# A change to a kernel

A Trainium2 kernel in raw Bass. Each change is traced through the code before it is run; then its result is given, and at the end why.

## The inputs

From the reference program:

~~~python
D_MODEL = 1024
BATCH = 1
SEQ = 256
DEPTH = 2
GRID_W = 64
NA_HEADS = 8
NA_HEAD_DIM = 64
NA_WIDTH = NA_HEADS * NA_HEAD_DIM
NA_KR_MAX = 8
NA_KW = 16
HY_WIDTH = 512
HY_SHORT = 3
HY_POS_BANDS = 16
HY_POS_DIM = 1 + 2 * HY_POS_BANDS
HY_FFN_HIDDEN = 64
HY_DECAY_TARGET = 1e-2
HY_FAST_PCT = 0.3
HY_SLOW_PCT = 1.5
HY_FILTER_SCALE = 0.03
N_BRANCHES = 2
IN_WIDTH = 3 * NA_WIDTH + 3 * HY_WIDTH + N_BRANCHES * D_MODEL
PEER_HEADS = 8
PEER_NKEYS = 128
PEER_N = PEER_NKEYS * PEER_NKEYS
PEER_DKEY = 256
PEER_TOPK = 16
PEER_CHUNK = 128
EPS = 1e-6
kernel_name = "hybrid_na_hyena_peer_encoder"
_drawn_inputs = setup_inputs
def setup_inputs(seed: int = 0) -> dict:
    key = jax.random.key(seed)
    ks = iter(jax.random.split(key, 32))
    def nrm(shape, scale):
        return jax.random.normal(next(ks), shape, jnp.float32) * scale
    return {
        "x": nrm((BATCH, SEQ, D_MODEL), 1.0),
        "norm1_g": 1.0 + nrm((DEPTH, D_MODEL), 0.02),
        "w_in": nrm((DEPTH, D_MODEL, IN_WIDTH), D_MODEL ** -0.5),
        "gate_b": nrm((DEPTH, N_BRANCHES, D_MODEL), 0.02),
        "na_q_g": 1.0 + nrm((DEPTH, NA_HEAD_DIM), 0.02),
        "na_k_g": 1.0 + nrm((DEPTH, NA_HEAD_DIM), 0.02),
        "na_rpb": nrm((DEPTH, NA_HEADS, 2 * NA_KR_MAX - 1, 2 * NA_KW - 1), 0.02),
        "hy_conv_w": nrm((DEPTH, HY_SHORT, 3 * HY_WIDTH), HY_SHORT ** -0.5),
        "hy_conv_b": nrm((DEPTH, 3 * HY_WIDTH), 0.02),
        "hy_w1": nrm((DEPTH, HY_POS_DIM, HY_FFN_HIDDEN), HY_POS_DIM ** -0.5),
        "hy_b1": nrm((DEPTH, HY_FFN_HIDDEN), 0.02),
        "hy_freq": 1.0 + nrm((DEPTH, HY_FFN_HIDDEN), 0.02),
        "hy_w2": nrm((DEPTH, HY_FFN_HIDDEN, HY_FFN_HIDDEN), HY_FFN_HIDDEN ** -0.5),
        "hy_b2": nrm((DEPTH, HY_FFN_HIDDEN), 0.02),
        "hy_w3": nrm((DEPTH, HY_FFN_HIDDEN, 2 * HY_WIDTH), HY_FILTER_SCALE * HY_FFN_HIDDEN ** -0.5),
        "hy_bias": nrm((DEPTH, HY_WIDTH), 1.0),
        "w_up_na": nrm((DEPTH, NA_WIDTH, D_MODEL), NA_WIDTH ** -0.5),
        "w_up_hy": nrm((DEPTH, HY_WIDTH, D_MODEL), HY_WIDTH ** -0.5),
        "w_out": nrm((DEPTH, D_MODEL, D_MODEL), D_MODEL ** -0.5),
        "norm2_g": 1.0 + nrm((DEPTH, D_MODEL), 0.02),
        "peer_wq": nrm((DEPTH, D_MODEL, PEER_HEADS * PEER_DKEY), D_MODEL ** -0.5),
        "peer_subkeys": nrm((DEPTH, PEER_HEADS, 2, PEER_NKEYS, PEER_DKEY // 2), (PEER_DKEY // 2) ** -0.5),
        "peer_u": nrm((DEPTH, PEER_N, D_MODEL), D_MODEL ** -0.5),
        "peer_v": nrm((DEPTH, PEER_N, D_MODEL), D_MODEL ** -0.5),
    }
def setup_inputs(seed=0):
    import zlib
    import numpy as np
    out = dict(_drawn_inputs(seed))
    spreads = {}
    factors = {'gate_b': 8.0,
     'na_q_g': 8.0,
     'na_k_g': 8.0,
     'na_rpb': 8.0,
     'hy_b1': 8.0,
     'hy_freq': 8.0,
     'hy_b2': 8.0,
     'norm2_g': 8.0,
     'peer_wq': 2.918,
     'peer_subkeys': 2.918,
     'peer_u': 3.248,
     'peer_v': 2.905}
    for name, (base, spread) in spreads.items():
        noise = np.random.default_rng([zlib.crc32(name.encode()), seed]).standard_normal(out[name].shape)
        drawn = base * np.exp(spread * noise) if base else spread * noise
        out[name] = __import__('jax').numpy.asarray(drawn.astype(out[name].dtype))
    for name, factor in factors.items():
        out[name] = (out[name] * factor).astype(out[name].dtype)
    return out
~~~

## The kernel

This version passes the check below. Parts that the changes do not touch are left out, as marked.

~~~python
import math
from contextlib import ExitStack
import numpy as np
import concourse.bass as bass
from concourse import mybir
from concourse.alu_op_type import AluOpType as ALU
P = 128
D = 1024
S = 256
DEPTH = 2
GRID_W = 64
ROWS = S // GRID_W
NH = 8
HD = 64
KR_MAX = 8
KW = 16
HW = 512
BANDS = 16
POS = 1 + 2 * BANDS
FFN = 64
PH = 8
NK = 128
TOPK = 16
EPS = 1e-6
KT = D // P
TT = S // P
RING = 4
HT = D // 2
T_QK, T_V, T_HY, T_GATE = 0, 8, 12, 24
T_UP, T_OUT, T_WQ, T_U = 40, 48, 56, 72
T_VT = T_U + NK
TILES = T_VT + NK
# ... lines 33 to 41 left out
TOK = 4
# ... lines 43 to 45 left out
C_G1, C_G2, C_GB, C_QG, C_KG, C_CW, C_CB = 0, 8, 16, 32, 33, 34, 70
N_COLS = 82
QUAD = P // 4
# ... lines 49 to 56 left out
VECTOR_HEAD = 8
# ... lines 58 to 63 left out
TABLE_SCALE = 2.0 ** 12
EXPERT_SCALE = 2.0 ** 8
ROW_SCALE = 2.0 ** 6
PRODUCT_SCALE = ROW_SCALE * TABLE_SCALE
MAGIC = 1.5 * 2.0 ** 23
TWO_PI_HI = 6.28125
# ... lines 70 to 76 stand in the diff
    return sum(not made_by_vector(t) for t in range(tile + 1))
class Signal:
    def __init__(self, sem, per_layer):
        self.sem, self.per_layer = sem, per_layer
    def at(self, layer, count):
        return layer * self.per_layer + count
def encoder_kernel(nc, x_in, stream, subkeys, cols, ffn_cols, w1_in, w2_in, w3_in, skip_in, rpb_in,
                   pos_in, dft_in, decay_in, spread_in, mask_in, mats_in, iota_in, out):
    ctx = ExitStack()
    with ctx:
# ... lines 87 to 90 left out
        def sig(name, per_layer):
            return Signal(sem(name), per_layer)
# ... lines 93 to 103 left out
        iota = sb("iota", [P, P])
        iota_k = sb("iota_k", [P, TOPK])
        eps_col = sb("eps_col", [P, 1])
        iota_t = sb("iota_t", [P, NK, 2], FP16)
        cols_sb = sb("cols_sb", [P, DEPTH, N_COLS])
        half_gate_b = sb("half_gate_b", [P, DEPTH, 16])
# ... lines 110 to 118 left out
        bank = [ctx.enter_context(nc.psum_tensor(f"bank{i}", [P, 512], F32)) for i in range(8)]
        identity, mean_all, by_head = mats[:, 0, :], mats[:, 1, :], mats[:, 2, :]
        experts = arena[:, :].rearrange("p (j t) -> p j t", t=S)
        def part(kb, *dims, dt=F32):
            n = int(np.prod(dims))
            v = arena[:, int(kb * 256):int(kb * 256) + n]
            if dt != F32:
                v = v.bitcast(dt)
            names = "abcd"[:len(dims)]
            if len(dims) > 1:
                sizes = {c: d for c, d in zip(names[1:], dims[1:])}
                v = v.rearrange(f"p ({' '.join(names)}) -> p {' '.join(names)}", **sizes)
            return v
# ... lines 132 to 135 left out
        raw_hi = [None, halves("raw_hi1", 49), halves("raw_hi2", 8)]
        raw_lo = [None, halves("raw_lo1", 24), halves("raw_lo2", 16)]
# ... lines 138 to 145 left out
        v_tok = part(32, TT, HW)
        prod = part(36, TT, 2, HW)
# ... lines 148 to 154 stand in the diff
        w2 = part(73.25, FFN)
        ffn_col = part(73.5, 4)
# ... lines 157 to 162 stand in the diff
        probs_T = part(101, 2, TT, S)
        dft = part(105, 4, TT, P)
# ... lines 165 to 167 left out
        pos = part(118, TT, P)
# ... lines 169 to 191 left out
        expd = part(127, TT, PH * TOPK)
        slots = norm_tmp[:, :, :].rearrange("p a b -> p (a b)").rearrange("p (t c s) -> p t c s", t=TT, c=3)
        keys_ps = bank[4][:, 0:NK]
        iota_ps = bank[4][:, NK:NK + TOPK]
        index_ps = bank[4][:, S:2 * S].rearrange("p (h s k) -> p h s k", s=2, k=TOPK)
        second_ps = bank[5][:, 0:PH * TOPK].rearrange("p (h k) -> p h k", k=TOPK)
# ... lines 198 to 203 stand in the diff
        attn_ps = [bank[7][:, 0:S]] * (NH // 2 - 1) + [bank[2][:, S:2 * S]]
        delta = [bank[2], bank[3], bank[4], bank[5]]
# ... lines 206 to 217 left out
        iota_in_sbuf = sem("iota_in_sbuf")
        mats_loaded = sem("mats_loaded")
        x_loaded = [sem(f"x_loaded{b}") for b in range(KT // 2)]
        net_in = sig("net_in", 16 * 4)
# ... lines 222 to 236 left out
        tile_done = sig("tile_done", TILES)
# ... lines 238 to 241 left out
        gate_bias_ready = sem("gate_bias_ready")
# ... lines 243 to 249 left out
        h_made = sig("h_made", KT)
        h_hi_ready = sig("h_hi_ready", KT)
        h_ready = sig("h_ready", KT)
        ffn_done = sig("ffn_done", 2)
        arg_ready = sig("arg_ready", 2)
        sin_done = sig("sin_done", 2)
        tile_copied = sig("tile_copied", 36)
        q2_ready = sig("q2_ready", 2 * PH)
        v_ready = sig("v_ready", 2)
# ... lines 259 to 262 left out
        v_scale_ready = sig("v_scale_ready", 1)
# ... lines 264 to 274 left out
        probs_ready = sig("probs_ready", NH)
        pT_done = sig("pT_done", NH)
        pT_ready = sig("pT_ready", NH)
        pv_done = sig("pv_done", NH // 2)
# ... lines 279 to 316 left out
        dve_chain = sem("dve_chain")
# ... lines 318 to 323 left out
        def _(sp):
# ... lines 325 to 327 left out
            def refill(l, i, group, slot):
                tile = (group - 1) * RING + slot
                if group:
                    low_wait(sp, l, i, tile)
                else:
                    low_wait(sp, l - 1, i, TILES + tile)
                load(i * RING + (l * TILES + group * RING + slot), slot)
            def layer_loads(l):
                at = slice(l, l + 1)
                def small(signal, dst, src):
                    sp.dma_start(dst, src).then_inc(signal.sem, 16)
                def offsets(r):
                    qt, p0 = r // 2, (r % 2) * GRID_W
                    small(tables_in, bias[p0:p0 + GRID_W, qt, :, :].rearrange("c h s -> c (h s)"),
                          rpb_in[at, r, :, :, :, :].rearrange("a c h k n -> (a c) (h k n)"))
                if l:
                    sp.wait_ge(x_summed.sem, x_summed.at(l - 1, 1))
# ... lines 345 to 359 left out
                for slot in range(RING):
                    refill(l, 0, 2, slot)
                    if slot == 0:
                        small(table_in, dft, dft_in)
                    elif slot == 2:
                        small(tables_in, mask, mask_in)
                for r in range(ROWS):
                    for slot in (2 * (r % 2), 2 * (r % 2) + 1):
# ... lines 368 to 376 stand in the diff
            def load_x(b):
                two = slice(2 * b, 2 * b + 2)
                sp.dma_start(xT[:, two, :], x_in[:, two, :]).then_inc(x_loaded[b], 16)
            def load_half(tile, half):
                columns = slice(half * HT, (half + 1) * HT)
                sp.dma_start(ring[:, tile, columns], stream[tile:tile + 1, :, columns].rearrange("a p n -> (a p) n")
# ... lines 383 to 392 left out
            sp.dma_start(mats[:, :, :], mats_in).then_inc(mats_loaded, 16)
            load(3, 3)
            sp.dma_start(iota[:, :], iota_in).then_inc(iota_in_sbuf, 16)
# ... lines 396 to 400 left out
            def store(n, b, tokens):
                two = slice(2 * b, 2 * b + 2)
                sp.wait_ge(x_summed.sem, x_summed.at(DEPTH - 1, n))
                sp.dma_start(out[:, two, tokens], xT[:, two, tokens]).then_inc(stored, 16)
# ... lines 405 to 409 left out
            sp.wait_ge(stored, 16 * 6)
        @block.gpsimd
        def _(pool):
            def pool_low(l, i, tile):
                slot = tile % RING
                pool.wait_ge(ring_scaled.sem, ring_scaled.at(l, i * RING + scaled_by_scalar(tile)))
                pool.tensor_tensor(w_lo[:, slot, :], ring[:, slot, :], w_hi[:, slot, :], ALU.subtract
                                   ).then_inc(low_by_pool.sem, 1)
            def head_bias(l, h):
                if h == 0:
                    pool.wait_ge(tables_in.sem, tables_in.at(l, tables_in.per_layer))
                pool.tensor_tensor(bias[:, :, h, :], bias[:, :, h, :],
# ... lines 422 to 428 stand in the diff
                    for s in range(RING):
                        pool_low(l, i, T_U + s)
# ... lines 431 to 440 left out
        def _(act):
            steps = [0]
            def high_wait(l, i, tile):
                slot = ring_full[tile % RING]
                act.wait_ge(slot.sem, slot.at(l, i * 16 + 16 * (tile // RING + 1)))
                if tile >= RING:
                    act.wait_ge(tile_done.sem, tile_done.at(l, i * RING + (tile + 1 - RING)))
                elif l:
                    act.wait_ge(tile_done.sem, tile_done.at(l - 1, TILES + tile + 1 - RING))
            def high_part(l, i, tile):
                high_wait(l, i, tile)
                slot = tile % RING
                nc.scalar.activation(w_hi[:, slot, :], ring[:, slot, :], ACT.Copy, scale=TABLE_SCALE
                                     ).then_inc(hi_ready.sem, 1)
            def scale_tile(tile):
                slot = tile % RING
# ... lines 457 to 467 left out
            act.dma_start(cols_sb[:, :, :], cols).then_inc(cols_in, 16)
            def act_layer(l):
                n_split = [0]
                col = cols_sb[:, l, :]
# ... lines 472 to 476 left out
                def link(ins):
                    steps[0] += 1
                    ins.then_inc(act_chain, 1)
                    act.wait_ge(act_chain, steps[0])
# ... lines 481 to 486 left out
                def split_behind(tile):
                    assert n_split[0] == tile + RING
                    split_next()
# ... lines 490 to 559 left out
                for m in range(8):
# ... lines 561 to 564 left out
                    nc.scalar.activation(qk_sq[:, m, :], bank[m % 4][:, 0:S], ACT.Square, scale=1.0 / PRODUCT_SCALE
                                         ).then_inc(tile_copied.sem, 1)
                    split_behind(T_QK + m)
                    if 4 <= m <= 6:
                        norm_high(1, ((0,), (1, 2), (3,))[m - 4])
                def hyena_in(n):
                    if l == 0 and n == 0:
# ... lines 572 to 620 stand in the diff
                            link(last)
                    last.then_inc(exp_done.sem, 1)
                def keep_even(ri):
                    act.wait_ge(zf_done.sem, zf_done.at(l, 2 * ri + 1))
                    nc.scalar.activation(z_even[:, ri, :], bank[4 + 2 * ri][:, :], ACT.Copy
                                         ).then_inc(z_even_kept.sem, 1)
                load_table(ACT.Exp)
                hyena_in(10)
                head_exp(0)
                hyena_in(11)
                head_exp(1)
                if l == 0:
# ... lines 633 to 641 stand in the diff
                        keep_even(0)
                    gate(2 * h + 1)
                    if h % 2 and h + 2 < NH:
                        head_exp(h + 2)
                    if h == NH - 2:
# ... lines 647 to 651 left out
                def merged_high(m):
                    act.wait_ge(merged_sum.sem, merged_sum.at(l, m + 1))
                    dst = act_hi[:, m, :] if m < 4 else merged_hi[:, m - 4, :]
                    nc.scalar.activation(dst, bank[m % 4][:, S:2 * S], ACT.Copy, scale=1.0 / TABLE_SCALE
                                         ).then_inc(merged_hi_ready.sem, 1)
                def mixed_high(ct):
                    act.wait_ge(mixed_made.sem, mixed_made.at(l, ct + 1))
                    nc.scalar.activation(act_hi[:, 4 + ct, :].rearrange("p (t e) -> p e t", e=TT),
                                         bank[4 + ct][:, 0:S].rearrange("p (e t) -> p e t", e=TT), ACT.Copy,
                                         scale=ROW_SCALE).then_inc(mixed_hi_ready.sem, 1)
# ... lines 662 to 689 left out
                for n in range(8):
                    tt, g = n // 4, n % 4
                    act.wait_ge(score_done.sem, score_done.at(l, n + 1))
                    nc.scalar.activation(s_all[:, tt, g * 512:(g + 1) * 512], bank[4 + g][:, :], ACT.Copy,
                                         scale=1.0 / PRODUCT_SCALE).then_inc(score_copied.sem, 1)
# ... lines 695 to 770 left out
        def _(dve):
# ... lines 772 to 775 left out
            def low_part(l, i, tile):
                slot = tile % RING
                dve.wait_ge(hi_ready.sem, hi_ready.at(l, i * RING + (tile + 1)))
                V.scalar_tensor_tensor(w_lo[:, slot, :], ring[:, slot, :], TABLE_SCALE, w_hi[:, slot, :],
                                       ALU.mult, ALU.subtract).then_inc(low_by_vector.sem, 1)
# ... lines 781 to 789 left out
            def dve_layer(l):
                col = cols_sb[:, min(l, DEPTH - 1), :]
                def link(ins):
                    count[0] += 1
                    ins.then_inc(dve_chain, 1)
                    dve.wait_ge(dve_chain, count[0])
# ... lines 796 to 818 left out
                def make_h(n, b):
                    gain = (C_G1, C_G2)[n - 1]
                    if b >= 2:
                        dve.wait_ge(h_ready.sem, h_ready.at(l, (n - 1) * (KT // 2) + b - 1))
# ... lines 823 to 826 left out
                    ins.then_inc(h_made.sem, 1)
                def h_low(n, b):
                    dve.wait_ge(h_hi_ready.sem, h_hi_ready.at(l, (n - 1) * (KT // 2) + b + 1))
                    two = slice(2 * b, 2 * b + 2)
                    V.tensor_tensor(act_lo[:, two, :].rearrange("p a t -> p (a t)"), h_ps[b % 2][:, :],
                                    act_hi[:, two, :].rearrange("p a t -> p (a t)"),
                                    ALU.subtract).then_inc(h_ready.sem, 1)
                def normalised(n, between):
                    make_h(n, 0)
                    make_h(n, 1)
                    between(0)
                    h_low(n, 0)
                    make_h(n, 2)
                    between(1)
                    h_low(n, 1)
                    make_h(n, 3)
                    between(2)
                    h_low(n, 2)
                    between(3)
                    h_low(n, 3)
                def attention_parts(p):
                    dve.wait_ge(pv_done.sem, pv_done.at(l, p + 1))
                    link(V.tensor_scalar(attn_hi[:, p, :], attn_ps[p], 1.0 / TABLE_SCALE, None, ALU.mult))
                    V.scalar_tensor_tensor(attn_lo[:, p, :], attn_ps[p], 1.0 / TABLE_SCALE, attn_hi[:, p, :],
# ... lines 851 to 863 stand in the diff
                    V.tensor_scalar(v_out[:, 1, :], bank[5][:, :], 1.0 / (EXPERT_SCALE * TABLE_SCALE), None, ALU.mult
                                    ).then_inc(sum_by_dve.sem, 1)
                def x_pair(b):
                    return xT[:, 2 * b:2 * b + 2, :].rearrange("p a t -> p (a t)")
                def add_delta(b, dst):
                    dve.wait_ge(delta_done.sem, delta_done.at(l - 1, b + 1))
                    V.tensor_tensor(dst, delta[b][:, :], x_pair(b), ALU.add).then_inc(x_summed.sem, 1)
# ... lines 871 to 875 left out
                if l == DEPTH:
# ... lines 877 to 879 left out
                    for tt in range(TT):
                        for b in (2, 3):
# ... lines 882 to 885 left out
                            dst = xT[:, 2 * b:2 * b + 2, tt * P:(tt + 1) * P]
                            V.tensor_tensor(dst, last_turned(tt, b), dst, ALU.add).then_inc(x_summed.sem, 1)
# ... lines 888 to 917 left out
                for tile in range(RING, VECTOR_HEAD - 1):
                    low_part(l, 0, tile)
                inverse_rms(1)
                low_part(l, 0, VECTOR_HEAD - 1)
                link(V.reciprocal(v_rms[:, 1, :], v_rms[:, 0, :]))
                link(V.scalar_tensor_tensor(v_tmp_ps, v_ms_ps, EPS, v_rms[:, 1, :], ALU.add, ALU.mult))
# ... lines 924 to 933 stand in the diff
                                           ALU.mult, ALU.add).then_inc(taps_added.sem, 1)
                def normalise_qk(n):
                    dve.wait_ge(spread_done.sem, spread_done.at(l, n + 1))
                    gain = C_QG if n < 2 else C_KG
                    V.scalar_tensor_tensor(qk_n[:, 2 * n:2 * n + 2, :].rearrange("p a t -> p (a t)"),
# ... lines 939 to 952 stand in the diff
                                ).then_inc(qk_var_ready.sem, 1)
                dve.wait_ge(qk_root.sem, qk_root.at(l, 1))
# ... lines 955 to 969 stand in the diff
                                ).then_inc(dft_lo_ready.sem, 1)
                conv(2)
                conv(3)
# ... lines 973 to 987 left out
                conv(5)
                for ri in range(2):
                    dve.wait_ge(even_kept.sem, even_kept.at(l, ri + 1))
                    dve.wait_ge(spec_done.sem, spec_done.at(l, 2 * ri + 2))
                    even, odd = even_part[:, ri, :], bank[5 + 2 * ri][:, :]
# ... lines 993 to 998 stand in the diff
                    link(V.scalar_tensor_tensor(scores[:, h % 2, :, :],
                                                bank[4 + h % 2][:, :].rearrange("p (a t) -> p a t", a=TT),
                                                HD ** -0.5, bias[:, :, h, :], ALU.mult, ALU.add))
                    V.tensor_reduce(soft[:, h % 2, 0, :], scores[:, h % 2, :, :], AX, ALU.max, negate=True
# ... lines 1003 to 1041 stand in the diff
                    first, second = bank[4 + 2 * ri][:, :], bank[5 + 2 * ri][:, :]
                    link(V.tensor_tensor(first, z_even[:, ri, :], second, ALU.add))
# ... lines 1044 to 1068 left out
                def up_product(m):
                    if m % 2:
                        dve.wait_ge(tile_done.sem, tile_done.at(l, T_UP + m // 2 + 1))
                    else:
                        dve.wait_ge(up_half.sem, up_half.at(l, m // 2 + 1))
                def gated_attention(m):
                    up_product(m)
                    V.scalar_tensor_tensor(merged[:, m, :], gates[:, m, :], 1.0, bank[m % 4][:, 0:S],
                                           ALU.add, ALU.mult).then_inc(up_used.sem, 1)
# ... lines 1078 to 1301 left out
        def _(pe):
            T = nc.tensor
            def pe_layer(l):
# ... lines 1305 to 1320 left out
                def contract(out_, i, tile, wait=None, parts=(act_hi, act_lo)):
                    hi, lo = parts
                    high_ready(i, tile)
                    for k in range(KT):
                        if wait is not None:
                            wait(k)
                        for moving in (hi, lo):
                            T.matmul(out_, weights(w_hi, tile, k), moving[:, k, :], start=(k == 0 and moving is hi),
                                     stop=False, skip_group_check=True)
                    parts_ready(i, tile)
                    for k in range(KT):
                        ins = T.matmul(out_, weights(w_lo, tile, k), hi[:, k, :], start=False, stop=(k == KT - 1),
                                       skip_group_check=True)
                    return ins
                def trunk_part(n):
                    def wait(k):
                        pe.wait_ge(raw_ready.sem, raw_ready.at(l, (n - 1) * KT + k + 1))
                    return wait
# ... lines 1339 to 1347 stand in the diff
                        if l:
                            pe.wait_ge(x_kept.sem, x_kept.at(l - 1, 4))
                        for tt in range(TT):
                            T.matmul(v_ms_ps[:, tt:tt + 1], norm_tmp[:, 1, tt * P:(tt + 1) * P],
# ... lines 1352 to 1356 left out
                def spread_scales():
                    for i in range(2):
                        for j in range(4):
                            rows = slice(j * QUAD, (j + 1) * QUAD)
# ... lines 1361 to 1364 left out
                def first_parts(tile, half, high):
                    if l or half:
                        (high_ready if high else parts_ready)(0, tile)
                    else:
                        pe.wait_ge((head_hi if high else head_lo)[tile], 1)
# ... lines 1370 to 1380 left out
                def first_second_halves():
# ... lines 1382 to 1400 left out
                    for tile in range(HEAD):
                        for k in ks[2:]:
                            ins = row_parts(tile, w_hi, raw_lo[1], k, raw_ready)
                        ins.then_inc(tile_done.sem, 1)
                def first_low_rows(tile, half):
# ... lines 1406 to 1409 left out
                    if half:
                        ins.then_inc(tile_done.sem, 1)
# ... lines 1412 to 1430 left out
                for m in range(HEAD, 8):
                    if m < 4 and l:
                        pe.wait_ge(x_kept.sem, x_kept.at(l - 1, m - 1))
# ... lines 1434 to 1481 stand in the diff
                for n in range(4):
                    sd, e = n // TT, n % TT
# ... lines 1484 to 1490 stand in the diff
                    T.matmul(out_, dft_lo[:, ri, e, :], hi, start=False, stop=False)
                    return T.matmul(out_, dft_hi[:, ri, e, :], lo, start=False, stop=True)
# ... lines 1493 to 1497 left out
                def head_pair(p):
                    if p:
                        pe.wait_ge(scores_ready.sem, scores_ready.at(l, 2 * p))
                    for qt in range(TT):
                        for j in range(2):
                            rows = slice(j * HD, (j + 1) * HD)
                            ins = T.matmul(bank[4 + j][:, qt * S:(qt + 1) * S], qk_n[rows, p, qt * P:(qt + 1) * P],
# ... lines 1505 to 1515 stand in the diff
                    pe.wait_ge(z_ready.sem, z_ready.at(l, 1))
                    pe.wait_ge(scores_ready.sem, scores_ready.at(l, NH))
                    for tt in range(TT):
                        for ct in range(4):
                            ins = T.transpose(bank[4 + tt][:, ct * P:(ct + 1) * P],
# ... lines 1521 to 1526 left out
                for h in range(NH):
                    project(T_GATE + 2 * h, 20 + 2 * h)
                    pe.wait_ge(probs_ready.sem, probs_ready.at(l, h + 1))
                    if h:
                        pe.wait_ge(pT_ready.sem, pT_ready.at(l, h))
# ... lines 1532 to 1535 left out
                    ins.then_inc(pT_done.sem, 1)
# ... lines 1537 to 1541 left out
                    pe.wait_ge(pT_ready.sem, pT_ready.at(l, h + 1))
# ... lines 1543 to 1556 left out
                def up(n, wait=None):
                    for j in (0, 1):
# ... lines 1559 to 1564 left out
                        for k in range(4):
                            if wait is not None:
                                wait(k)
                            first, parts = (0, (attn_hi, attn_lo)) if n < 4 else (4, (act_hi, act_lo))
# ... lines 1569 to 1760 left out
    pos = np.concatenate([t, np.cos(f * w), -np.sin(f * w)], axis=-1).astype(f32)
# ... lines 1762 to 1783 left out
    iota = np.tile(np.arange(P, dtype=f32), (P, 1))
# ... lines 1785 to 1842 left out
~~~

## The check

Each version is built for the chip and then run in the instruction-level simulator with its race detector on. The run must end, and the outputs must be finite and agree with the reference within bounds. A version can fail by a data race, a semaphore race, a deadlock, NaN or inf, wrong values, a read of memory that it has not written, or a refusal by the build. The simulator fills memory that was never written with NaN and refuses most reads of bytes that still belong to an earlier tile. The race detector takes semaphore waits and drains, with what follows from them, as order. Queue order serves between TensorE's matmuls and transposes, except in the row-tile case below; on another engine it does not order a compute instruction's write after an earlier compute instruction's read, whatever the distance. It also counts as data races, when nothing orders them, two engines on one PSUM bank and 32-partition quadrant, reads included; two matmuls from different row tiles of one tiling mode into one bank and quadrant; and two Pool instructions in which different Q7 cores both read or both write the same 16 partitions, the cores being counted from each operand's start partition. A wait on an engine's compute instruction covers its earlier compute instructions. Most reads of SBUF or PSUM bytes last written under another tensor's name are refused, padding included.

## Change 1, to the kernel above

~~~diff
--- before.py
+++ after.py
@@ -70,7 +70,7 @@
 TWO_PI_LO = 2.0 * math.pi - TWO_PI_HI
 PI_BELOW = 3.1415925
 def made_by_vector(tile):
-    return tile < VECTOR_HEAD or tile >= T_VT
+    return tile < VECTOR_HEAD or tile >= T_VT or (T_GATE <= tile < T_UP and tile % 2 == 1)
 def lows_by_engine(tile):
     return sum(made_by_vector(t) == made_by_vector(tile) for t in range(tile + 1))
 def scaled_by_scalar(tile):
@@ -148,7 +148,7 @@
         z_even = part(44, 2, HW)
         u = part(49, 12, S)
         gates = part(61, 16, S)
-        h1, h2, arg, turns = part(61, P), part(62, P), part(63, P), part(64, P)
+        h1, h2, arg = part(61, P), part(62, P), part(63, P)
         w3 = part(65, 2, HW)
         w3_sd = part(69, 2, HW)
         w1 = part(73, FFN)
@@ -157,6 +157,7 @@
         bias = part(77, TT, NH, S)
         scores = part(93, 2, TT, S)
         probs = part(97, 2, TT, S)
+        exp_ps = [bank[n][:, S:2 * S] for n in range(4)]
         qk_tmp = part(93, 3, S)
         spread = part(97, 2, P)
         even_part = part(69, 2, HW)
@@ -198,6 +199,7 @@
         second_of_ps = bank[5][:, P:2 * P]
         weight_ps = bank[4][:, S:S + WEIGHT_PARTS * P]
         v_out = part(8, 4, 512)
+        net_ps, angle, turns = bank[3][:, S:S + P], bank[2][:, S:S + P], bank[2][:, S + P:2 * S]
         ms_ps, rms_ps = bank[4][:, 0:S], bank[4][:, S:2 * S]
         v_ms_ps, v_tmp_ps = bank[5][:, 0:TT], bank[5][:, TT:2 * TT]
         h_ps = [bank[6], bank[7]]
@@ -368,9 +370,12 @@
                         refill(l, 0, 3 + r // 2, slot)
                         if slot % 2 == 0:
                             offsets(r)
-                with sp.Fori(0, T_VT // RING + 1 - 5) as i:
+                for group in range(5, T_UP // RING + 1):
                     for slot in range(RING):
-                        refill(l, i, 5, slot)
+                        refill(l, 0, group, slot)
+                with sp.Fori(0, (T_VT - T_UP) // RING) as i:
+                    for slot in range(RING):
+                        refill(l, i, T_UP // RING + 1, slot)
                 with sp.Fori(0, GROUPS - 1 - T_VT // RING) as i:
                     for slot in range(RING):
                         refill(l, i, T_VT // RING + 1, slot)
@@ -422,7 +427,8 @@
                                    mask.unsqueeze(1).to_broadcast([P, TT, S]), ALU.add).then_inc(bias_ready.sem, 1)
             def pool_layer(l):
                 for tile in range(VECTOR_HEAD, T_U):
-                    pool_low(l, 0, tile)
+                    if not made_by_vector(tile):
+                        pool_low(l, 0, tile)
                     if MASK_AT <= tile < MASK_AT + NH:
                         head_bias(l, tile - MASK_AT)
                 with pool.Fori(0, NK // RING) as i:
@@ -572,49 +578,53 @@
                         act.wait_ge(taps_scaled, 1)
                     tile_wait(T_HY + n)
                     middle, shift = C_CW + 3 * n + 1, C_CB + n
-                    nc.scalar.activation(u[:, n, :], bank[n % 4][:, 0:S], ACT.Identity, scale=col[:, middle:middle + 1],
+                    nc.scalar.activation(u[:, n, :], bank[(n + 2) % 4][:, 0:S], ACT.Identity, scale=col[:, middle:middle + 1],
                                          bias=col[:, shift:shift + 1]).then_inc(tile_copied.sem, 1)
                     split_behind(T_HY + n)
                 def sine(n, dst):
                     act.wait_ge(arg_ready.sem, arg_ready.at(l, n))
-                    nc.scalar.activation(dst, arg, ACT.Sin).then_inc(sin_done.sem, 1)
+                    nc.scalar.activation(dst, angle, ACT.Sin).then_inc(sin_done.sem, 1)
                 split_behind(T_V)
                 split_behind(T_V + 1)
+                split_behind(T_V + 2)
                 act.wait_ge(qk_var_ready.sem, qk_var_ready.at(l, 1))
                 root(qk_tmp, rms_ps, P, qk_root.sem)
                 sine(1, h1)
-                split_behind(T_V + 2)
                 split_behind(T_V + 3)
                 act.wait_ge(v_scale_ready.sem, v_scale_ready.at(l, 1))
                 for tt in range(TT):
-                    nc.scalar.activation(v_tok[:, tt, :], bank[6 + tt][:, :], ACT.Copy,
+                    nc.scalar.activation(v_tok[:, tt, :], bank[tt][:, :], ACT.Copy,
                                          scale=v_rms[:, 2, tt:tt + 1]).then_inc(v_ready.sem, 1)
+                for n in range(2):
+                    hyena_in(n)
                 sine(2, h2)
                 act.wait_ge(table_in.sem, table_in.at(l, table_in.per_layer))
                 nc.scalar.activation(dft_hi, dft[:, 0:2, :, :], ACT.Copy).then_inc(dft_hi_ready.sem, 1)
-                for n in range(4):
+                for n in range(2, 5):
                     hyena_in(n)
                 for n in range(4):
                     act.wait_ge(filters_ready.sem, filters_ready.at(l, n + 1))
                     nc.scalar.activation(filters_hi[:, n, :], filters[:, n // TT, n % TT, :], ACT.Copy
                                          ).then_inc(filters_hi_ready.sem, 1)
-                for n in range(4, 7):
+                for n in range(5, 8):
                     hyena_in(n)
                 for ri in range(2):
                     act.wait_ge(spec_done.sem, spec_done.at(l, 2 * ri + 1))
                     nc.scalar.activation(even_part[:, ri, :], bank[4 + 2 * ri][:, :], ACT.Copy
                                          ).then_inc(even_kept.sem, 1)
-                for n in range(7, 10):
+                for n in range(8, 10):
                     hyena_in(n)
                 def gate(m):
                     tile_wait(T_GATE + m)
-                    nc.scalar.activation(gates[:, m, :], bank[m % 4][:, 0:S], ACT.Tanh, scale=0.5 / PRODUCT_SCALE,
+                    nc.scalar.activation(gates[:, m, :], bank[(m + 2) % 4][:, 0:S], ACT.Tanh, scale=0.5 / PRODUCT_SCALE,
                                          bias=half_gate_b[:, l, m:m + 1]).then_inc(tile_copied.sem, 1)
                     split_behind(T_GATE + m)
                 def head_exp(h):
                     act.wait_ge(scores_ready.sem, scores_ready.at(l, h + 1))
+                    if h >= 2:
+                        act.wait_ge(probs_ready.sem, probs_ready.at(l, h - 1))
                     for qt in range(TT):
-                        last = nc.scalar.activation(probs[:, h % 2, qt, :], scores[:, h % 2, qt, :], ACT.Exp,
+                        last = nc.scalar.activation(exp_ps[2 * (h % 2) + qt], scores[:, h % 2, qt, :], ACT.Exp,
                                                     bias=soft[:, h % 2, 0, qt:qt + 1],
                                                     accum_out=soft[:, h % 2, 1, qt:qt + 1])
                         if qt == 0:
@@ -633,9 +643,6 @@
                     act.wait_ge(gate_bias_ready, 1)
                 for h in range(NH):
                     gate(2 * h)
-                    act.wait_ge(pT_done.sem, pT_done.at(l, h + 1))
-                    nc.scalar.activation(probs_T[:, h % 2, :, :], bank[6][:, :].rearrange(
-                        "p (k q) -> p k q", k=TT), ACT.Copy).then_inc(pT_ready.sem, 1)
                     if h % 2 and h + 1 < NH:
                         head_exp(h + 1)
                     if h == NH - 1:
@@ -851,13 +858,13 @@
                                            ALU.mult, ALU.subtract).then_inc(attn_ready.sem, 1)
                 def sine_argument(n, b):
                     dve.wait_ge(ffn_done.sem, ffn_done.at(l, n))
-                    link(V.tensor_scalar(arg, bank[5][:, 0:P], ffn_col[:, b:b + 1], ffn_col[:, 1:2],
+                    link(V.tensor_scalar(arg, net_ps, ffn_col[:, b:b + 1], ffn_col[:, 1:2],
                                          ALU.add, ALU.mult))
                     link(V.tensor_scalar(turns, arg, 1.0 / (2.0 * math.pi), MAGIC, ALU.mult, ALU.add))
                     link(V.tensor_scalar(turns, turns, MAGIC, None, ALU.subtract))
                     link(V.scalar_tensor_tensor(arg, turns, -TWO_PI_HI, arg, ALU.mult, ALU.add))
                     link(V.scalar_tensor_tensor(arg, turns, -TWO_PI_LO, arg, ALU.mult, ALU.add))
-                    V.tensor_scalar(arg, arg, PI_BELOW, -PI_BELOW, ALU.min, ALU.max
+                    V.tensor_scalar(angle, arg, PI_BELOW, -PI_BELOW, ALU.min, ALU.max
                                     ).then_inc(arg_ready.sem, 1)
                 def sum_copy():
                     dve.wait_ge(v_sum.sem, v_sum.at(l - 1, 1))
@@ -924,10 +931,14 @@
                 link(V.scalar_tensor_tensor(v_tmp_ps, v_tmp_ps, -0.5, v_rms[:, 1, :], ALU.mult, ALU.mult))
                 V.scalar_tensor_tensor(v_rms[:, 2, :], v_tmp_ps, 1.5, v_rms[:, 1, :], ALU.add, ALU.mult
                                        ).then_inc(v_scale_ready.sem, 1)
-                normalised(1, lambda s: None)
+                def first_sine(s):
+                    if s == 1:
+                        dve.wait_ge(net_in.sem, net_in.at(l, net_in.per_layer))
+                        sine_argument(1, 0)
+                normalised(1, first_sine)
                 def conv(n):
                     dve.wait_ge(tile_copied.sem, tile_copied.at(l, 8 + n + 1))
-                    w, rows = C_CW + 3 * n, bank[n % 4]
+                    w, rows = C_CW + 3 * n, bank[(n + 2) % 4]
                     link(V.scalar_tensor_tensor(u[:, n, 1:S], rows[:, 0:S - 1], col[:, w:w + 1], u[:, n, 1:S],
                                                 ALU.mult, ALU.add))
                     V.scalar_tensor_tensor(u[:, n, 0:S - 1], rows[:, 1:S], col[:, w + 2:w + 3], u[:, n, 0:S - 1],
@@ -939,14 +950,6 @@
                                            qk_raw[:, 2 * n:2 * n + 2, :].rearrange("p a t -> p (a t)"),
                                            col[:, gain:gain + 1], bank[4 + n][:, :], ALU.mult, ALU.mult
                                            ).then_inc(qk_ready.sem, 1)
-                if l == 0:
-                    dve.wait_ge(iota_in_sbuf, 16)
-                    V.tensor_copy(iota_k[:, :], iota[:, 0:TOPK])
-                    V.tensor_copy(iota_t[:, :, :], iota[:, :].unsqueeze(2).to_broadcast([P, NK, 2]))
-                    V.tensor_scalar(half_gate_b[:, :, :], cols_sb[:, :, C_GB:C_GB + 16], 0.5, None, ALU.mult
-                                    ).then_inc(gate_bias_ready, 1)
-                dve.wait_ge(net_in.sem, net_in.at(l, net_in.per_layer))
-                sine_argument(1, 0)
                 dve.wait_ge(ss_done.sem, ss_done.at(l, 1))
                 link(V.tensor_tensor(rms_ps, ms_ps, norm_tmp[:, 2, :], ALU.mult))
                 V.tensor_tensor(rms_ps, rms_ps, norm_tmp[:, 2, :], ALU.mult
@@ -955,15 +958,15 @@
                 link(refine(qk_tmp, rms_ps, ms_ps, ms_ps, P))
                 V.tensor_tensor(qk_tmp[:, 2, :], ms_ps, norm_tmp[:, 2, :], ALU.mult
                                 ).then_inc(qk_scale_ready.sem, 1)
-                dve.wait_ge(sin_done.sem, sin_done.at(l, 1))
-                sine_argument(2, 2)
                 dve.wait_ge(taps_in.sem, taps_in.at(l, taps_in.per_layer))
                 V.tensor_tensor(w3_sd[:, 0, :], w3[:, 0, :], w3[:, 1, :], ALU.add)
                 V.tensor_tensor(w3_sd[:, 1, :], w3[:, 0, :], w3[:, 1, :], ALU.subtract
                                 ).then_inc(w3_ready.sem, 1)
+                dve.wait_ge(sin_done.sem, sin_done.at(l, 1))
+                sine_argument(2, 2)
+                conv(0)
                 for n in range(4):
                     normalise_qk(n)
-                conv(0)
                 conv(1)
                 dve.wait_ge(dft_hi_ready.sem, dft_hi_ready.at(l, 1))
                 V.tensor_tensor(dft_lo, dft[:, 0:2, :, :], dft_hi.bitcast(F32), ALU.subtract
@@ -993,6 +996,12 @@
                     V.tensor_tensor(spectrum[:, ri, 0, :], even, odd, ALU.add)
                     first, second = (odd, even) if ri else (even, odd)
                     V.tensor_tensor(spectrum[:, ri, 1, :], first, second, ALU.subtract).then_inc(spec_ready.sem, 1)
+                if l == 0:
+                    dve.wait_ge(iota_in_sbuf, 16)
+                    V.tensor_copy(iota_k[:, :], iota[:, 0:TOPK])
+                    V.tensor_copy(iota_t[:, :, :], iota[:, :].unsqueeze(2).to_broadcast([P, NK, 2]))
+                    V.tensor_scalar(half_gate_b[:, :, :], cols_sb[:, :, C_GB:C_GB + 16], 0.5, None, ALU.mult
+                                    ).then_inc(gate_bias_ready, 1)
                 def head_scores(h):
                     dve.wait_ge(scores_done.sem, scores_done.at(l, h + 1))
                     dve.wait_ge(bias_ready.sem, bias_ready.at(l, h + 1))
@@ -1003,39 +1012,54 @@
                                     ).then_inc(scores_ready.sem, 1)
                 def normalise_probs(h):
                     dve.wait_ge(exp_done.sem, exp_done.at(l, h + 1))
+                    if h >= 2:
+                        dve.wait_ge(pT_done.sem, pT_done.at(l, h - 1))
                     link(V.reciprocal(soft[:, h % 2, 2, :], soft[:, h % 2, 1, :]))
                     for qt in range(TT):
-                        ins = V.tensor_scalar(probs[:, h % 2, qt, :], probs[:, h % 2, qt, :],
+                        ins = V.tensor_scalar(probs[:, h % 2, qt, :], exp_ps[2 * (h % 2) + qt],
                                               soft[:, h % 2, 2, qt:qt + 1], None, ALU.mult)
                         if qt == 0:
                             link(ins)
                     ins.then_inc(probs_ready.sem, 1)
+                def keep_turned(h):
+                    dve.wait_ge(pT_done.sem, pT_done.at(l, h + 1))
+                    if h >= 2:
+                        dve.wait_ge(pv_done.sem, pv_done.at(l, h // 2))
+                    V.tensor_copy(probs_T[:, h % 2, :, :], bank[6][:, :].rearrange("p (k q) -> p k q", k=TT)
+                                  ).then_inc(pT_ready.sem, 1)
                 conv(6)
                 conv(7)
                 head_scores(0)
                 head_scores(1)
                 conv(8)
                 conv(9)
+                low_part(l, 0, T_GATE + 1)
                 conv(10)
                 normalise_probs(0)
                 for p in range(NH // 2):
                     if p:
                         attention_parts(p - 1)
+                    keep_turned(2 * p)
                     normalise_probs(2 * p + 1)
                     if p + 1 < NH // 2:
                         if p == 0:
                             conv(11)
+                            low_part(l, 0, T_GATE + 3)
                         head_scores(2 * p + 2)
                         head_scores(2 * p + 3)
                         if p == 0:
                             dve.wait_ge(taps_added.sem, taps_added.at(l, 12))
                             V.tensor_tensor(zT[:, :, :], u[:, 4:8, :], u[:, 8:12, :], ALU.mult
                                             ).then_inc(z_ready.sem, 1)
+                        low_part(l, 0, T_GATE + 4 * p + 5)
+                        keep_turned(2 * p + 1)
                         normalise_probs(2 * p + 2)
+                        low_part(l, 0, T_GATE + 4 * p + 7)
                 for tt in range(TT):
                     dve.wait_ge(z_hi_ready.sem, z_hi_ready.at(l, tt + 1))
                     V.tensor_tensor(z_lo[:, tt, :], bank[4 + tt][:, :], z_hi[:, tt, :].bitcast(F32), ALU.subtract
                                     ).then_inc(z_lo_ready.sem, 1)
+                keep_turned(NH - 1)
                 def mixed_halves(ri):
                     dve.wait_ge(z_even_kept.sem, z_even_kept.at(l, ri + 1))
                     dve.wait_ge(zf_done.sem, zf_done.at(l, 2 * ri + 2))
@@ -1339,9 +1363,14 @@
                 def project(tile, m, wait=None, parts=(act_hi, act_lo)):
                     if 12 <= m < 24:
                         pe.wait_ge(taps_added.sem, taps_added.at(l, m - 11))
+                    elif 10 <= m < 12:
+                        pe.wait_ge(v_ready.sem, v_ready.at(l, m - 9))
+                    elif 8 <= m < 10:
+                        pe.wait_ge(tile_copied.sem, tile_copied.at(l, m - 1))
                     elif m >= 4:
                         pe.wait_ge(tile_copied.sem, tile_copied.at(l, m - 3))
-                    contract(bank[m % 4][:, 0:S], 0, tile, wait=wait, parts=parts).then_inc(tile_done.sem, 1)
+                    at = bank[(m if m < 8 else m + 2) % 4][:, 0:S]
+                    contract(at, 0, tile, wait=wait, parts=parts).then_inc(tile_done.sem, 1)
                 def mean_square(n):
                     pe.wait_ge(sum_ready.sem, sum_ready.at(l, n))
                     if n == 1:
@@ -1434,48 +1463,45 @@
                     if m == 7:
                         pe.wait_ge(net_in.sem, net_in.at(l, net_in.per_layer))
                     project(T_QK + m, m, first_mean if m == 4 else None, raw_parts(1))
-                pe.wait_ge(v_scale_ready.sem, v_scale_ready.at(l, 1))
                 for e in range(TT):
-                    ins = T.matmul(bank[5][e * FFN:(e + 1) * FFN, 0:P], w1[0:POS, :], pos[0:POS, e, :],
+                    ins = T.matmul(net_ps[e * FFN:(e + 1) * FFN, :], w1[0:POS, :], pos[0:POS, e, :],
                                    start=True, stop=True)
                 ins.then_inc(ffn_done.sem, 1)
+                pe.wait_ge(tile_copied.sem, tile_copied.at(l, 6))
                 for n in range(4):
-                    if n == 1:
+                    if n == 3:
                         pe.wait_ge(tile_copied.sem, tile_copied.at(l, 8))
+                        pe.wait_ge(v_scale_ready.sem, v_scale_ready.at(l, 1))
                         for i in range(2):
                             for j in range(4):
                                 ins = T.matmul(bank[4][j * QUAD:(j + 1) * QUAD, 0:S], head_columns(i),
                                                qk_sq[:, 2 * j + i, :], start=(i == 0), stop=(i == 1))
                         ins.then_inc(ss_done.sem, 1)
-                    if n == 0:
-                        pe.wait_ge(h_ready.sem, h_ready.at(l, KT // 2))
                     parts_ready(0, T_V + n)
                     for half in range(2):
                         k, columns = 2 * n + half, slice(half * HT, (half + 1) * HT)
                         high, low = (w_[:, (T_V + n) % RING, columns] for w_ in (w_hi, w_lo))
                         for tt in range(TT):
                             tokens = slice(tt * P, (tt + 1) * P)
-                            T.matmul(bank[6 + tt][:, :], raw_hi[1][:, k, tokens], high, start=(k == 0), stop=False)
-                            T.matmul(bank[6 + tt][:, :], raw_hi[1][:, k, tokens], low, start=False, stop=False)
-                            ins = T.matmul(bank[6 + tt][:, :], raw_lo[1][:, k, tokens], high, start=False,
+                            T.matmul(bank[tt][:, :], raw_hi[1][:, k, tokens], high, start=(k == 0), stop=False)
+                            T.matmul(bank[tt][:, :], raw_hi[1][:, k, tokens], low, start=False, stop=False)
+                            ins = T.matmul(bank[tt][:, :], raw_lo[1][:, k, tokens], high, start=False,
                                            stop=(k == KT - 1))
                     ins.then_inc(tile_done.sem, 1)
-                    if n == 3:
-                        pe.wait_ge(arg_ready.sem, arg_ready.at(l, 1))
-                        pe.wait_ge(sin_done.sem, sin_done.at(l, 1))
-                        for e in range(TT):
-                            rows = slice(e * FFN, (e + 1) * FFN)
-                            ins = T.matmul(bank[5][rows, 0:P], w2[rows, :], h1[rows, :], start=True, stop=True)
-                        ins.then_inc(ffn_done.sem, 1)
+                pe.wait_ge(h_ready.sem, h_ready.at(l, KT // 2))
                 project(T_HY, 8)
                 project(T_HY + 1, 9)
+                pe.wait_ge(arg_ready.sem, arg_ready.at(l, 1))
+                pe.wait_ge(sin_done.sem, sin_done.at(l, 1))
+                for e in range(TT):
+                    rows = slice(e * FFN, (e + 1) * FFN)
+                    ins = T.matmul(net_ps[rows, :], w2[rows, :], h1[rows, :], start=True, stop=True)
+                ins.then_inc(ffn_done.sem, 1)
                 pe.wait_ge(qk_scale_ready.sem, qk_scale_ready.at(l, 1))
-                pe.wait_ge(arg_ready.sem, arg_ready.at(l, 2))
-                pe.wait_ge(v_ready.sem, v_ready.at(l, 2))
                 pe.wait_ge(taps_in.sem, taps_in.at(l, taps_in.per_layer))
                 spread_scales()
-                project(T_HY + 2, 10)
-                project(T_HY + 3, 11)
+                for n in range(2, 5):
+                    project(T_HY + n, 8 + n)
                 pe.wait_ge(sin_done.sem, sin_done.at(l, 2))
                 pe.wait_ge(w3_ready.sem, w3_ready.at(l, 1))
                 pe.wait_ge(qk_ready.sem, qk_ready.at(l, 4))
@@ -1484,7 +1510,7 @@
                     rows = slice(e * FFN, (e + 1) * FFN)
                     T.matmul(bank[4 + n][:, :], h2[rows, :], w3_sd[rows, sd, :], start=True, stop=True
                              ).then_inc(taps_done.sem, 1)
-                for n in range(4, 7):
+                for n in range(5, 8):
                     project(T_HY + n, 8 + n)
                 def transformed(out_, ri, e, hi, lo):
                     T.matmul(out_, dft_hi[:, ri, e, :], hi, start=True, stop=False)
@@ -1505,11 +1531,10 @@
                                            qk_n[rows, 4 + p, :], start=True, stop=True)
                             if qt:
                                 ins.then_inc(scores_done.sem, 1)
-                project(T_HY + 7, 15)
                 project(T_HY + 8, 16)
+                project(T_HY + 9, 17)
                 pe.wait_ge(spec_ready.sem, spec_ready.at(l, 2))
                 head_pair(0)
-                project(T_HY + 9, 17)
                 project(T_HY + 10, 18)
                 project(T_HY + 11, 19)
                 def turn_mixed():
~~~

### Trace

1. Hunks in order.
- `made_by_vector`: odd gate tiles 25..39 get their low parts from VectorE.
- `turns` leaves the arena.
- `exp_ps`: upper halves of banks 0..3.
- `net_ps` = `bank[3][:, 256:384]`, `angle` = `bank[2][:, 256:384]`, `turns` = `bank[2][:, 384:512]`.
- SP refills: groups 5..10 unrolled, then a loop from group 11.
- Pool skips tiles made by VectorE.
- ACT: hyena and gate reads move to bank `(n+2)%4`, `v_tok` reads `bank[tt]`, the sine reads `angle`, exp writes `exp_ps`, the `probs_T` copy is removed, order changes.
- DVE: `sine_argument(1, 0)` moves inside `normalised`; `conv` banks rotate; new `keep_turned` and `low_part` calls; the iota block moves later.
- PE: `project` banks and waits; FFN matmuls into `net_ps`; V matmuls into banks 0, 1; `ss_done` at n == 3; reordered projections.

2. Refill counts. `T_VT` = 72 + 128 = 200. Before: 200//4 + 1 − 5 = 46 groups, 5..50. After: groups 5..10 (6), then (200 − 40)//4 = 40 groups, 11..50. The total is again 46. In the loop, `tile` = 40..43 at i = 0 and all looped tiles up to 199 are Pool tiles, so the stride of 4 lows per trip holds. DVE lows: 25, 27, then p = 0: 29, 31; p = 1: 33, 35; p = 2: 37, 39. All eight odd tiles, ascending, matching `lows_by_engine`.

3. First FFN matmul into bank 3. It follows `project(T_QK + 7, 7)`, which writes `bank[3][:, 0:S]` and ends in `.then_inc(tile_done.sem, 1)` (value 8). The next PE instructions are `T.matmul(net_ps[e * FFN:(e + 1) * FFN, :], ...)`, e = 0, 1, covering partitions 0..127 of bank 3. The old wait `pe.wait_ge(v_scale_ready...)` is removed, and the wait `tile_copied.at(l, 6)` comes after these matmuls. On ACT, the loop `for m in range(8)` at m = 7 runs `activation(qk_sq[:, m, :], bank[m % 4][:, 0:S], ACT.Square ...)`, reading bank 3, and it must follow `tile_done` 8 to see tile 7. So ACT reads bank 3 and PE writes bank 3, both released by tile 7's last matmul. Does anything order them? PE has no wait between `project(7)` and the FFN matmuls; its waits inside `project(7)` (`tile_copied` 4, `net_in`, parts) all precede tile 7's completion and so cannot cover ACT's read of it. ACT's wait lines 561 to 564 are left out; the printed lines show no ACT wait on `ffn_done`, and `ffn_done` is waited on only in `sine_argument`. The Trainium skill, "PSUM — Partial Sum Buffer", states that two engines on one bank and quadrant collide even at disjoint columns. The columns differ (0..255 against 256..383), the bank and all four quadrants are the same. This pair is unordered in layer 0.

4. DVE's read of `net_ps`. `first_sine(1)` runs `sine_argument(1, 0)` after `make_h(1, 2)`: waits `net_in`, `ffn_done` 1, then `V.tensor_scalar(arg, net_ps, ...)` reads bank 3. ACT's Square of m = 7 reads bank 3 too. What DVE knows of ACT at that point: `h_low(1, 0)` waits `h_hi_ready` 1, from `norm_high(1, (0,))`, issued at m = 4. That covers ACT up to m = 4, not m = 7 or m = 6. The read at m = 7 and this DVE read are two engines on bank 3 with no wait between them, reads included. A second unordered pair.

5. DVE writes `turns` and `angle` in bank 2. ACT reads `bank[2][:, 0:S]` at m = 6 (tile 6). DVE's knowledge comes through `ffn_done` 1: PE finished tile 7, after `tile_copied` 4 (m = 3). Through `h_hi_ready` 1: m = 4. ACT's m = 6 read is not covered: a third pair, on bank 2. Operand legality closes: `scalar_tensor_tensor(arg, turns, -TWO_PI_HI, arg, ...)` has one PSUM tensor input, and all PSUM writes are fp32.

6. Is a hang met before step 3? DVE's `first_sine` waits for `ffn_done` 1, which needs tiles 0..7 on PE. Those use `raw_parts(1)`, not `act_lo`, and their lows (`low_part` up to tile 7) are issued before `normalised`. ACT at m = 5 runs `norm_high(1, (1, 2))`, needing `make_h` of blocks 1 and 2, both issued before `between(1)`. At m = 6 `norm_high(1, (3,))` needs `make_h(1, 3)`, issued after `sine_argument`. `project(7)` waits `tile_copied` 4, tile 7's high part, from `split_behind(3)`, and its low part, so `ffn_done` 1 arrives without ACT passing m = 6. No cycle; step 3's matmuls are reached.

7. V into banks 0, 1. `tile_copied.at(l, 6)` covers ACT's Squares of m = 4, 5, the last readers of banks 0 and 1. `project(10)`, `project(11)` land on banks 0, 1 and wait `v_ready` 1, 2. `project(8)` on bank 2 waits `tile_copied` 7, `project(9)` on bank 3 waits 8. `h_ready` 4 before `project(8)` covers DVE's first `sine_argument`. ACT's `sine(1, h1)` reads `angle` in bank 2 after `qk_var_ready`, which follows `ss_done` at n == 3; PE's `project(T_HY, 8)` writes bank 2 and `sin_done` 1 is waited only after `project(9)`. `project(8)` needs tile 12's high part, from `split_behind(T_V)`, issued before the sine. That leaves ACT's read of `angle` against PE's write of bank 2 open as well.

8. Second FFN matmul writes bank 3 straight after `project(9)` signals `tile_done`; ACT's `hyena_in(1)` reads `bank[3][:, 0:S]` on that signal. PE waits only `arg_ready` 1 and `sin_done` 1, both earlier. Same shape of conflict as step 3, later. The two matmuls use rows 0..63 and 64..127 with outputs in different quadrants, so they do not conflict with each other.

9. `exp_ps`. `head_exp(0)` writes upper halves of banks 0, 1 after `hyena_in(10)`; PE's `project(19)` for n = 11 targets bank (19+2)%4 = 1 and waits `taps_added` 8 only. ACT's write into bank 1 and PE's matmuls there are unordered, and gate projections rotate over the same banks throughout. The added waits (`probs_ready` h − 1, `pT_done` h − 1, `pv_done` h//2) order only the reuse of `exp_ps`, `probs` and `probs_T`.

10. Moved iota block: `gate_bias_ready` is raised before `head_scores(0)`, and ACT waits on it after `head_exp(1)`; consistent. SBUF shrinks and PSUM uses existing banks, so no space question arises.

11. Weighing. Counts balance and no cycle precedes the FFN matmul. The earliest fault, certain on every schedule, is step 3: PE writes `net_ps` in bank 3 while ACT reads tile 7 from bank 3 with no wait between them. Steps 4, 5, 7, 8 and 9 give further bank conflicts. The run should stop on a PSUM bank data race in layer 0.

Verdict before the run: it fails with a data race (chance of passing: 4 in 100).

### Result

The version failed with a data race.

~~~text
PsumBankConflict: PSUM bank conflict (core 0): DVE WRITE(bank2) and the earlier Activation READ(bank2) both use PSUM bank 2, partitions 0-31, and nothing orders them: the earlier instruction is Activation instruction #48 and engine DVE is only synchronized with Activation instructions through #40.
Prior Instruction I-968 : ACT Activation out=[dt.float32@arena_set+5632:[[32768, 128], [1, 256]]] in=[dt.float32@bank2_set:[[512, 128], [1, 256]], 0, 0.000003814697265625, 0] func=ActivationFunctionType.Square  update:S[tile_copied]++1
Current Instruction I-2831 : DVE TensorScalarPtr wait:S[dve_chain]>=9 out=[dt.float32@bank2_set+384:[[512, 128], [1, 128]]] in=[dt.float32@arena_set+16128:[[32768, 128], [1, 128]], 0.15915494309189535, 12582912] op0=AluOpType.mult reverse0=False op1=AluOpType.add reverse1=False apply_transpose=False is_tensor_scalar_addr=False is_scalar_tensor_tensor=False is_tensor_tensor_scan=False negate_second_output=False  update:S[dve_chain]++1
~~~

## Trying a fix

Step 5 found it: `turns` at `bank2_set+384` is DVE's write, and Activation #48 is the `Square` of m = 6 on bank 2, beyond #40. The network needs a bank free of projections; steps 7 to 9 need waits, and `exp_ps` and the last `attn_ps` need ordered turns.

~~~diff
--- before.py
+++ after.py
@@ -200,9 +200,9 @@
         weight_ps = bank[4][:, S:S + WEIGHT_PARTS * P]
         v_out = part(8, 4, 512)
-        net_ps, angle, turns = bank[3][:, S:S + P], bank[2][:, S:S + P], bank[2][:, S + P:2 * S]
+        net_ps, angle, turns = bank[5][:, P:2 * P], bank[5][:, S:S + P], bank[5][:, S + P:2 * S]
         ms_ps, rms_ps = bank[4][:, 0:S], bank[4][:, S:2 * S]
         v_ms_ps, v_tmp_ps = bank[5][:, 0:TT], bank[5][:, TT:2 * TT]
         h_ps = [bank[6], bank[7]]
-        attn_ps = [bank[7][:, 0:S]] * (NH // 2 - 1) + [bank[2][:, S:2 * S]]
+        attn_ps = [bank[7][:, 0:S]] * (NH // 2 - 1) + [bank[0][:, S:2 * S]]
         delta = [bank[2], bank[3], bank[4], bank[5]]
         def last_turned(tt, b):
@@ -637,18 +637,16 @@
                 load_table(ACT.Exp)
                 hyena_in(10)
+                hyena_in(11)
+                act.wait_ge(taps_added.sem, taps_added.at(l, 11))
                 head_exp(0)
-                hyena_in(11)
-                head_exp(1)
                 if l == 0:
                     act.wait_ge(gate_bias_ready, 1)
                 for h in range(NH):
                     gate(2 * h)
-                    if h % 2 and h + 1 < NH:
-                        head_exp(h + 1)
                     if h == NH - 1:
                         keep_even(0)
                     gate(2 * h + 1)
-                    if h % 2 and h + 2 < NH:
-                        head_exp(h + 2)
+                    if h + 1 < NH:
+                        head_exp(h + 1)
                     if h == NH - 2:
                         for tt in range(TT):
@@ -1464,4 +1462,5 @@
                         pe.wait_ge(net_in.sem, net_in.at(l, net_in.per_layer))
                     project(T_QK + m, m, first_mean if m == 4 else None, raw_parts(1))
+                pe.wait_ge(v_scale_ready.sem, v_scale_ready.at(l, 1))
                 for e in range(TT):
                     ins = T.matmul(net_ps[e * FFN:(e + 1) * FFN, :], w1[0:POS, :], pos[0:POS, e, :],
@@ -1499,4 +1498,5 @@
                 ins.then_inc(ffn_done.sem, 1)
                 pe.wait_ge(qk_scale_ready.sem, qk_scale_ready.at(l, 1))
+                pe.wait_ge(sin_done.sem, sin_done.at(l, 2))
                 pe.wait_ge(taps_in.sem, taps_in.at(l, taps_in.per_layer))
                 spread_scales()
@@ -1566,4 +1566,6 @@
                     project(T_GATE + 2 * h + 1, 20 + 2 * h + 1)
                     pe.wait_ge(pT_ready.sem, pT_ready.at(l, h + 1))
+                    if h == NH - 1:
+                        pe.wait_ge(tile_copied.sem, tile_copied.at(l, 35))
                     if h % 2 == 0:
                         if h + 2 < NH:
@@ -1581,4 +1583,7 @@
                     ins.then_inc(pv_done.sem, 1)
                 def up(n, wait=None):
+                    if n == 0:
+                        pe.wait_ge(attn_ready.sem, attn_ready.at(l, NH // 2))
+                        pe.wait_ge(tile_copied.sem, tile_copied.at(l, 36))
                     for j in (0, 1):
                         m = 2 * n + j
~~~

Bank 5 is idle between `v_scale_ready` and `spread_scales`, and both sine reads are now awaited. Each `head_exp` follows the gate pair on its banks, while PE returns there only after the matching `probs_ready`. The last attention pair takes bank 0 once head 6 is normalised. The risks are left-out PE order around `head_pair`, value products and `up`, where a new wait could close a cycle, and left-out counts for the odd gate tiles. Chance of passing: 57 in 100.

The patched version passed the check.

The patched version passes. The printed lines support a cure: `net_ps`, `angle` and `turns` stay in PSUM, but in bank 5, which no call of `project` writes, so VectorE's write of `turns` no longer shares a bank with the m = 6 Square. No hunk was tested alone, and the patch was not run on a chip. The forecast's "Each `head_exp` follows the gate pair on its banks" is false for head 0, which follows `hyena_in(10)`, `hyena_in(11)` and `taps_added` 11. The patch makes `up(0)` wait for all four `attn_ready` ahead of its first matmul, since the last attention pair now lies in bank 0. The forecast's `up` and `head_pair` risks were guesses at left-out lines.

## Why change 1 failed

The rule is from the Trainium skill, "PSUM — Partial Sum Buffer": two engines must not use one bank and quadrant unordered, even at disjoint columns. If the two overlap, a chip raises `PSUM_COLLISION` and the read can return wrong data. Before the change `turns` was `part(64, P)` in SBUF, and the network matmuls used bank 5 behind `v_scale_ready`.

The trace in hindsight. The trace ranked a wrong cause first; step 5 named the reported pair. Step 3 ("This pair is unordered") and step 4 ("no wait between them") are likely false: by step 6, `norm_high(1, (3,))` at m = 6 needs `make_h(1, 3)`, which VectorE issues after `sine_argument(1, 0)` and its `ffn_done` wait, so the m = 7 Square follows both bank 3 accesses. That rests on the left-out body of `norm_high`, as do steps 5 and 6. Step 11's "earliest fault, certain on every schedule, is step 3" falls with it; the bank 2 pair was met. No run showed the conflicts of steps 7, 8 and 9 in the failing version; the patched version moves the network to bank 5 and orders `exp_ps`. Step 10's "SBUF shrinks" is false but harmless: `turns` was a view of `arena`, and the change alters no allocation.

To carry over. When a scratch buffer moves from SBUF into spare columns of a PSUM bank, take each access to the buffer, list the other engines' accesses to the same bank and quadrants, and find the wait that orders each pair, whichever of the two comes first. Follow waits through a third engine in both directions before ranking a pair as unordered.
